# A change to a kernel

A Trainium2 kernel in Tile for eight cores. Each change is traced through the code before it is run; then its result is given, and at the end why.

## The inputs

From the reference program:

~~~python
D_MODEL = 1024
BATCH = 1
SEQ = 1024
DEPTH = 1
N_META = 16
HEAD_DIM = 64
CONV_WIDTH = D_MODEL // 4
CONV_HEADS = CONV_WIDTH // HEAD_DIM
CONV_K = 3
POOL_WIDTH = D_MODEL // 4
POOL_WINDOWS = (2, 4, 8, 16)
N_POOL_GROUPS = len(POOL_WINDOWS)
PG = POOL_WIDTH // N_POOL_GROUPS
ATTN_WIDTH = D_MODEL // 2
ATTN_HEADS = ATTN_WIDTH // HEAD_DIM
MIX_WIDTH = CONV_WIDTH + POOL_WIDTH + ATTN_WIDTH
IN_WIDTH = 3 * CONV_WIDTH + POOL_WIDTH + 3 * ATTN_WIDTH
D_FF = 4 * D_MODEL
Q_BLOCK = 128
EPS = 1e-6
SPLITS = (CONV_WIDTH, 2 * CONV_WIDTH, 3 * CONV_WIDTH,
          3 * CONV_WIDTH + POOL_WIDTH,
          3 * CONV_WIDTH + POOL_WIDTH + ATTN_WIDTH,
          3 * CONV_WIDTH + POOL_WIDTH + 2 * ATTN_WIDTH)
kernel_name = "hybrid_conv_pool_stickbreak_trunk"
_drawn_inputs = setup_float32
def setup_float32(seed: int = 0) -> dict:
    key = jax.random.key(0)
    ks = jax.random.split(key, 12)
    f32 = jnp.float32
    nrm = lambda k, s: jax.random.normal(k, s, f32)
    return {
        "x": nrm(ks[0], (BATCH, SEQ, D_MODEL)),
        "meta_tokens": nrm(ks[1], (N_META, D_MODEL)),
        "g_mix": 1.0 + 0.02 * nrm(ks[2], (DEPTH, D_MODEL)),
        "w_in": nrm(ks[3], (DEPTH, D_MODEL, IN_WIDTH)) * D_MODEL ** -0.5,
        "w_conv": nrm(ks[4], (DEPTH, CONV_K, CONV_WIDTH)) * CONV_K ** -0.5,
        "w_pool": nrm(ks[5], (DEPTH, N_POOL_GROUPS, PG, PG)) * PG ** -0.5,
        "pool_scale": 1.0 + 0.02 * nrm(ks[6], (DEPTH, POOL_WIDTH)),
        "w_out": nrm(ks[7], (DEPTH, MIX_WIDTH, D_MODEL)) * MIX_WIDTH ** -0.5,
        "g_mlp": 1.0 + 0.02 * nrm(ks[8], (DEPTH, D_MODEL)),
        "w_up": nrm(ks[9], (DEPTH, D_MODEL, D_FF)) * D_MODEL ** -0.5,
        "w_down": nrm(ks[10], (DEPTH, D_FF, D_MODEL)) * D_FF ** -0.5,
        "g_final": 1.0 + 0.02 * nrm(ks[11], (D_MODEL,)),
    }
def setup_float32(seed=0):
    import zlib
    import numpy as np
    out = dict(_drawn_inputs(seed))
    spreads = {}
    factors = {'meta_tokens': 2.744,
     'g_mix': 2.988,
     'pool_scale': 31.506,
     'g_mlp': 13.403,
     'g_final': 7.973}
    for name, (base, spread) in spreads.items():
        noise = np.random.default_rng([zlib.crc32(name.encode()), seed]).standard_normal(out[name].shape)
        drawn = base * np.exp(spread * noise) if base else spread * noise
        out[name] = __import__('jax').numpy.asarray(drawn.astype(out[name].dtype))
    for name, factor in factors.items():
        out[name] = (out[name] * factor).astype(out[name].dtype)
    return out
def setup_inputs():
    return {k: jnp.asarray(v).astype(jnp.bfloat16) for k, v in setup_float32(0).items()}
~~~

## The kernel

This version passes the check below.

~~~python
from contextlib import ExitStack
import numpy as np
import concourse.bass as bass
from concourse import mybir
from concourse.libnrt import PhysicalAddress, logical_to_physical_core_id
from concourse.masks import make_identity
from concourse.replica_groups import get_dma_mask_from_physical
F32 = mybir.dt.float32
BF = mybir.dt.bfloat16
AF = mybir.ActivationFunctionType
ALU = mybir.AluOpType
ET = mybir.EngineType
EPS = 1e-6
GROUP = [list(range(8))]
def input_shard_spec():
    return {
        "w_up": (None, None, "hbm"),
        "w_down": (None, None, "hbm"),
        "w_out": (None, None, "hbm"),
    }
def target(arm, rank):
    logical = arm.logical - arm.logical % 8 + rank
    phys = logical_to_physical_core_id(logical, arm.node_id_4)
    mask = get_dma_mask_from_physical(arm.pa.phys, phys)
    return PhysicalAddress.from_phys(phys, node_id=arm.node_id_4), mask
def pieces_of(m):
    n = -(-(16 + 128 * m) // 512)
    base, extra = divmod(m, n)
    sizes = [base + (1 if j >= n - extra else 0) for j in range(n)]
    cuts, at = [], 0
    for s in sizes:
        cuts.append((at, at + s))
        at += s
    return cuts
def kernel(tc, ins, outs):
    nc = tc.nc
    x, meta, w_in = ins["x"], ins["meta_tokens"], ins["w_in"]
    w_up, w_down, w_out = ins["w_up"], ins["w_down"], ins["w_out"]
    out = outs[0]
    V, S, G, T, Y = nc.vector, nc.scalar, nc.gpsimd, nc.tensor, nc.sync
    pid = Y.partition_id()
    par = Y.snap(pid % 2)
    opar = Y.snap(1 - par)
    pair = Y.snap(pid // 2)
    pid_t = T.partition_id()
    win = T.snap((pid_t // 2) * 1024)
    coef = np.zeros((2, 128, 5), np.float32)
    for p in range(2):
        for half in range(2):
            w = (2, 4, 8, 16)[2 * p + half]
            for c, j in enumerate((0, 1, 2, 4, 8)):
                coef[p, 64 * half : 64 * half + 64, c] = (1.0 / w if j < w else 0.0) - (j == 0)
    coef_d = nc.inline_tensor(coef.reshape(256, 5))
    es = ExitStack()
    sb = es.enter_context(tc.sbuf_pool(name="sb", bufs=1))
    ring2 = es.enter_context(tc.sbuf_pool(name="ring2", bufs=2))
    ring3 = es.enter_context(tc.sbuf_pool(name="ring3", bufs=3))
    xpool = es.enter_context(tc.sbuf_pool(name="xp", bufs=5))
    xT = sb.tile([128, 9, 8, 128], BF, name="xT")
    yr = [sb.tile([128, 8, 64], BF, name=f"yr{t}") for t in range(2)]
    ycp_o = sb.tile([128, 2, 2, 128], BF, name="ycp_o")
    hT_o = [sb.tile([128, 4, 128], BF, name=f"hT_o{t}") for t in range(2)]
    hs_o = sb.tile([128, 2], F32, name="hs_o")
    mT_o = [[sb.tile([128, 8, 128], BF, name=f"mT_o{t}{i}") for i in range(2)] for t in range(2)]
    og = [sb.tile([128, 8, 257], mybir.dt.int32, name=f"og{t}") for t in range(2)]
    with es, tc.collective(
        replica_groups=GROUP,
        shared_outs=[
            xT[:, 5:9], yr[0][:], yr[1][:], ycp_o[:], hT_o[0][:], hT_o[1][:], hs_o[:],
            *[m[:] for mt in mT_o for m in mt], og[0][:], og[1][:],
        ],
        sems=13,
    ) as cc, tc.manual_schedule():
        S_X, S_A2A, S_YCP, S_H, S_HS, S_M, S_G = 0, 1, 3, 4, 6, 7, 11
        def pair_send(dst, src, sem):
            for arm in tc.SwitchCoreId([ET.Pool]):
                pa, mask = target(arm, (arm.logical % 8) ^ 1)
                cc.remote_dma(
                    dst, src, remote_sem=cc.sems[sem], pid=pa.pnc, routing_id=pa.rid, dma_engine_mask=mask
                )
                cc.wait_inc(cc.sems[sem], bin(mask).count("1"), acquire=[dst])
        recent = []
        def load(dst, src, paced=True):
            i = Y.dma_start(out=dst, in_=src)
            if paced and len(recent) >= 3:
                tc.add_manual_dep(
                    i.ins, recent[-3].ins.name,
                    mybir.DependencyInfo(mybir.DependencyClass.Sync, mybir.DependencyReason.DATA),
                    reason="pace",
                )
            recent.append(i)
            return i
        ident = sb.tile([128, 128], BF, name="ident")
        make_identity(nc, ident[:])
        xm = sb.tile([16, 1024], BF, name="xm")
        xo = sb.tile([128, 2, 512], BF, name="xo")
        xq = x[0].rearrange("(t q p) d -> q p t d", t=2, p=128)
        own = xpool.tile([128, 1024], BF, name="xt")
        load(own[:], xq[bass.ds(pair, 1), :, 1, :].rearrange("o p d -> (o p) d"), False)
        load(
            xo[:, 1, :], xq[bass.ds(pair, 1), :, 1, bass.ds(par * 512, 512)].rearrange("o p d -> (o p) d"), False
        )
        load(xm[:], meta[:, :], False)
        xts = []
        def load_x(i):
            t_ = xpool.tile([128, 1024], BF, name="xt")
            load(t_[:], x[0, 128 * i : 128 * i + 128, :], False)
            xts.append(t_)
        load_x(0)
        prow = sb.tile([16, 128], BF, name="prow")
        load(prow[0:8, :], ins["g_mix"][0].rearrange("(a b) -> a b", b=128), False)
        load(
            prow[8:12, :], ins["g_mlp"][0].rearrange("(a b) -> a b", b=128)[bass.ds(par * 4, 4), :], False
        )
        load(prow[12:13, :], ins["pool_scale"][:, bass.ds(par * 128, 128)], False)
        load(prow[13:16, :], ins["w_conv"][0, :, bass.ds(par * 128, 128)], False)
        load_x(1)
        w_ina = w_in[0].rearrange("(a p) n -> p a n", p=128)
        wqkv = sb.tile([128, 8, 192], BF, name="wqkv")
        for c in (1, 0, 2):
            load(wqkv[:, :, 64 * c : 64 * c + 64], w_ina[:, :, bass.ds(pid * 64 + (1024 + 512 * c), 64)], False)
        load_x(2)
        load_x(3)
        wcp = [ring2.tile([128, 4, 512], BF, name="wcp") for _ in range(2)]
        for c in (2, 1, 0, 3):
            for h in range(2):
                load(
                    wcp[h][:, :, 128 * c : 128 * c + 128],
                    w_ina[:, 4 * h : 4 * h + 4, bass.ds(par * 128 + 256 * c, 128)],
                )
        cf = sb.tile([128, 5], F32, name="cf")
        load(cf[:], coef_d[:][bass.ds(par * 128, 128), :])
        wblk = sb.tile([128, 128], BF, name="wblk")
        V.memset(wblk[:], 0.0)
        for g in range(2):
            load(
                wblk[64 * g : 64 * g + 64, 64 * g : 64 * g + 64],
                ins["w_pool"][0].rearrange("g c d -> (g c) d")[bass.ds(par * 128 + 64 * g, 64), :],
            )
        load(xo[:, 0, :], xq[bass.ds(pair, 1), :, 0, bass.ds(par * 512, 512)].rearrange("o p d -> (o p) d"))
        wo = sb.tile([128, 8, 512], BF, name="wo")
        wor = w_out[0]
        for k, row in enumerate((par * 128, par * 128 + 256, opar * 128, opar * 128 + 256)):
            load(wo[:, k, :], wor[bass.ds(row, 128), :])
        for h in range(2):
            load(
                wo[:, 4 + 2 * h : 6 + 2 * h, :],
                wor[512 + 256 * h : 768 + 256 * h, :].rearrange("(a p) n -> p a n", p=128),
            )
        gf = sb.tile([128, 512], BF, name="gf")
        load(gf[:], ins["g_final"][bass.ds(par * 512, 512)].partition_broadcast(128))
        wu = [sb.tile([128, 8, 512], BF, name=f"wu{i}") for i in range(4)]
        w_upa = w_up[0].rearrange("(a p) n -> p a n", p=128)
        for i in range(4):
            for half, p_ in ((0, par), (1, opar)):
                for q in range(2):
                    load(
                        wu[i][:, 4 * half + 2 * q : 4 * half + 2 * q + 2, :],
                        w_upa[:, bass.ds(p_ * 4 + 2 * q, 2), 512 * i : 512 * i + 512],
                    )
        w_dna = w_down[0].rearrange("(a p) n -> p a n", p=128)
        wd = []
        def load_wd(i, tile_):
            p_ = par if i < 4 else opar
            for q in range(2):
                load(
                    tile_[:, 1024 * q : 1024 * q + 1024].rearrange("p (a n) -> p a n", a=2),
                    w_dna[:, bass.ds(p_ * 16 + (4 * (i % 4) + 2 * q), 2), :],
                )
            wd.append(tile_)
        for i in range(4):
            load_wd(i, sb.tile([128, 2048], BF, name=f"wd{i}"))
        mask = sb.tile([128, 128], BF, name="mask")
        G.memset(mask[:], 0.0)
        G.affine_select(
            out=mask[:], in_=mask[:], pattern=[[-1, 128]], compare_op=ALU.is_gt, fill=-30000.0, base=0,
            channel_multiplier=1,
        )
        mhalf = sb.tile([128, 8], F32, name="mhalf")
        G.memset(mhalf[:], -0.5)
        VV = sb.tile([128, 9, 64], BF, name="VV")
        G.memset(VV[:, 0, :], 0.0)
        NB = 3
        aa = [sb.tile([128, 9 * 128], BF, name=f"aa{i}") for i in range(NB)]
        for a_ in aa:
            G.memset(a_[:, 16:128], 0.0)
        mm = es.enter_context(tc.psum_pool(name="mm", bufs=3))
        pt = es.enter_context(tc.psum_pool(name="pt", bufs=2))
        pz = es.enter_context(tc.psum_pool(name="pz", bufs=2))
        pv = es.enter_context(tc.psum_pool(name="pv", bufs=1))
        ss = sb.tile([128, 6], F32, name="ss")
        rs = sb.tile([128, 6], F32, name="rs")
        def stat(i, src, n):
            junk = ring2.tile([128, 1024], BF, name="xn")
            S.activation(junk[0:n, :], src[0:n, :], AF.Square, accum_out=ss[0:n, i : i + 1])
            V.tensor_scalar(rs[0:n, i : i + 1], ss[0:n, i : i + 1], 1.0 / 1024, EPS, ALU.mult, ALU.add)
            G.tensor_tensor(rs[0:n, i : i + 1], rs[0:n, i : i + 1], mhalf[0:n, 0:1], ALU.pow)
        xgs = sb.tile([128, 4, 128], BF, name="xgs")
        stat(5, own, 128)
        stat(0, xm, 16)
        stat(1, xts[0], 128)
        xn = ring2.tile([128, 1024], BF, name="xn")
        V.tensor_scalar(xn[:, 0:512], xo[:, 1, :], rs[:, 5:6], None, ALU.mult)
        tp = pt.tile([128, 8, 128], BF, name="tp")
        for k in range(4):
            T.transpose(tp[:, k, :], xn[:, 128 * k : 128 * k + 128], ident[:])
        V.tensor_copy(xgs[:], tp[:, 0:4, :])
        inc = cc.remote_dma_broadcast_einops(
            xT[:, 5:9].rearrange("p j (h k) t -> p (j h) (k t)", h=2), xgs[:].rearrange("p k t -> p (k t)"),
            remote_sem=cc.sems[S_X], repeat="R p f -> S p R f",
        )
        cc.wait_inc(cc.sems[S_X], inc, acquire=[xT[:, 5:9]])
        def norm_tile(i):
            n = 16 if i == 0 else 128
            src = xm if i == 0 else xts[i - 1]
            xn = ring2.tile([128, 1024], BF, name="xn")
            V.tensor_scalar(xn[0:n, :], src[0:n, :], rs[0:n, i : i + 1], None, ALU.mult)
            tp = pt.tile([128, 8, 128], BF, name="tp")
            for k in range(8):
                T.transpose(tp[:, k, 0:n], xn[0:n, 128 * k : 128 * k + 128], ident[0:n, 0:n])
            V.tensor_copy(xT[:, i, :, 128 - n : 128], tp[:, :, 0:n])
        norm_tile(0)
        norm_tile(1)
        pc_p = pt.tile([128, 16], BF, name="tp")
        T.transpose(pc_p[:], prow[:], ident[0:16, 0:16])
        pc = sb.tile([128, 16], F32, name="pc")
        V.tensor_copy(pc[:], pc_p[:])
        stat(2, xts[1], 128)
        norm_tile(2)
        for k in range(8):
            V.tensor_scalar(wqkv[:, k, :], wqkv[:, k, :], pc[:, k : k + 1], None, ALU.mult)
        QT = sb.tile([64, 1024], BF, name="QT")
        KT = sb.tile([64, 1040], BF, name="KT")
        def project(t0, nt):
            if t0 == 0:
                kp = mm.tile([128, 512], F32, name="mm")
                for k in range(8):
                    T.matmul(
                        kp[0:64, 0:16], lhsT=wqkv[:, k, 64:128], rhs=xT[:, 0, k, 112:128],
                        start=(k == 0), stop=(k == 7),
                    )
                S.copy(KT[:, 0:16], kp[0:64, 0:16])
            n = 128 * nt
            qk = mm.tile([128, 512], F32, name="mm")
            for k in range(8):
                T.matmul(
                    qk[:, 0:n].rearrange("p (t n) -> p t n", t=nt), lhsT=wqkv[:, k, 0:128],
                    rhs=xT[:, 1 + t0 : 1 + t0 + nt, k, :], start=(k == 0), stop=(k == 7),
                )
            S.copy(QT[:, 128 * t0 : 128 * t0 + n], qk[0:64, 0:n])
            V.tensor_copy(KT[:, 16 + 128 * t0 : 16 + 128 * t0 + n], qk[64:128, 0:n])
            vp = mm.tile([128, 512], F32, name="mm")
            if t0 == 0:
                for k in range(8):
                    T.matmul(
                        vp[0:16, 256:320], lhsT=xT[:, 0, k, 112:128], rhs=wqkv[:, k, 128:192],
                        start=(k == 0), stop=(k == 7),
                    )
            for t in range(nt):
                for k in range(8):
                    T.matmul(
                        vp[:, 64 * t : 64 * t + 64], lhsT=xT[:, 1 + t0 + t, k, :], rhs=wqkv[:, k, 128:192],
                        start=(k == 0), stop=(k == 7),
                    )
            if t0 == 0:
                S.copy(VV[0:16, 0, :], vp[0:16, 256:320])
            S.copy(VV[:, 1 + t0 : 1 + t0 + nt, :].rearrange("p a b -> p (a b)"), vp[:, 0 : 64 * nt])
        ysrc = [sb.tile([128, 8, 64], BF, name=f"ysrc{t}") for t in range(2)]
        blocks = {}
        pieces = []
        for i in range(8):
            for b0, b1 in reversed(pieces_of(i + 1)):
                pieces.append((i, b0, b1))
        def stage_a(s):
            i, b0, b1 = pieces[s]
            diag = b1 == i + 1
            k0 = 0 if b0 == 0 else 16 + 128 * b0
            k1 = 16 + 128 * b1
            n = k1 - k0
            if diag:
                P_ = ring2.tile([128, 1041], F32, name="P")
                blocks[i] = P_
                V.memset(P_[:, k1 : k1 + 1], 1.0)
            P_ = blocks[i]
            a_ = aa[i % NB]
            z = pz.tile([128, 512], F32, name="z")
            if diag:
                T.matmul(
                    z[:, n - 128 : n], lhsT=ident[:], rhs=mask[:], start=True, stop=False, skip_group_check=True
                )
            T.matmul(
                z[:, 0:n], lhsT=QT[:, 128 * i : 128 * i + 128], rhs=KT[:, k0:k1], start=not diag, stop=True,
                skip_group_check=True,
            )
            p_ = ring2.tile([128, 512], F32, name="p")
            S.activation(p_[:, 0:n], z[:, 0:n], AF.Sigmoid, scale=-0.125)
            V.tensor_tensor_scan(
                P_[:, k0:k1][:, ::-1], p_[:, 0:n][:, ::-1], p_[:, 0:n][:, ::-1],
                1.0 if diag else P_[:, k1 : k1 + 1], ALU.mult, ALU.bypass,
            )
            if b0 == 0:
                G.tensor_tensor(a_[:, 0:16], P_[:, 1:17], P_[:, 0:16], ALU.subtract)
            kk = 16 + 128 * b0
            G.tensor_tensor(
                a_[:, 128 + 128 * b0 : 128 + 128 * b1], P_[:, kk + 1 : k1 + 1], P_[:, kk:k1], ALU.subtract
            )
        aTs = {}
        yvs = {}
        def stage_b(s):
            i, b0, b1 = pieces[s]
            lo = 0 if b0 == 0 else b0 + 1
            nb = b1 + 1 - lo
            tp = pt.tile([128, 8, 128], BF, name="tp")
            for b in range(nb):
                T.transpose(tp[:, b, :], aa[i % NB][:, 128 * (lo + b) : 128 * (lo + b) + 128], ident[:])
            aT = ring3.tile([128, 5, 128], BF, name="aT")
            S.copy(aT[:, 0:nb, :], tp[:, 0:nb, :])
            aTs[s] = aT
        def stage_c(s):
            i, b0, b1 = pieces[s]
            lo = 0 if b0 == 0 else b0 + 1
            nb = b1 + 1 - lo
            diag = b1 == i + 1
            if diag:
                yvs[i] = pv.tile([128, 64], F32, name="av")
            for b in reversed(range(nb)):
                T.matmul(
                    yvs[i][:], lhsT=aTs[s][:, b, :], rhs=VV[:, lo + b, :], start=(diag and b == nb - 1),
                    stop=(lo + b == 0),
                )
            if lo == 0:
                s0 = 2 * (i % 4)
                V.tensor_copy(
                    ysrc[i // 4][:, s0 : s0 + 2, :], yvs[i][:].unsqueeze(1).broadcast_to([128, 2, 64])
                )
        def send_y(t):
            inc = cc.remote_dma_broadcast_einops(
                yr[t][:], ysrc[t][:], remote_sem=cc.sems[S_A2A + t], rearrange="R p S f -> S p R f"
            )
            cc.wait_inc(cc.sems[S_A2A + t], inc, acquire=[yr[t][:]])
        dg = sb.tile([128, 3, 128], BF, name="dg")
        pw = sb.tile([128, 5, 128], BF, name="pw")
        ycp = sb.tile([128, 2, 2, 128], BF, name="ycp")
        cx = sb.tile([128, 2, 144], F32, name="cx")
        cs = sb.tile([128, 2, 144], BF, name="cs")
        cb = sb.tile([128, 2, 128], F32, name="cb")
        pin = sb.tile([128, 2, 144], BF, name="pin")
        xf = xT[:].rearrange("p j k t -> p (j k t)")
        def conv_weights():
            for j in range(3):
                G.tensor_scalar(dg[:, j, :], ident[:], pc[:, 13 + j : 14 + j], 1.0, ALU.mult, ALU.mult)
            for j in range(5):
                G.tensor_scalar(pw[:, j, :], wblk[:], cf[:, j : j + 1], 1.0, ALU.mult, ALU.mult)
        def scale_wcp(c):
            for k in range(8):
                w_ = wcp[k // 4][:, k % 4, 128 * c : 128 * c + 128]
                V.tensor_scalar(w_, w_, pc[:, k : k + 1], None, ALU.mult)
        def cproj(c):
            ps_ = mm.tile([128, 512], F32, name="mm")
            for k in range(8):
                w_ = wcp[k // 4][:, k % 4, 128 * c : 128 * c + 128]
                for t in range(2):
                    T.matmul(
                        ps_[:, 144 * t + 16 : 144 * t + 144], lhsT=w_,
                        rhs=xf[:, bass.ds(win + (1024 * (1 + 4 * t) + 128 * k), 128)],
                        start=(k == 0 and t == 0), stop=(k == 7), skip_group_check=True,
                    )
                    T.matmul(
                        ps_[:, 144 * t : 144 * t + 16], lhsT=w_,
                        rhs=xf[:, bass.ds(win + (1024 * 4 * t + 128 * k + 112), 16)],
                        start=False, stop=(k == 7), skip_group_check=True,
                    )
            return ps_[:, 0:288].rearrange("p (t n) -> p t n", t=2)
        def conv_a():
            S.copy(cx[:], cproj(2))
        def conv_b():
            V.tensor_mul(cs[:], cproj(1), cx[:])
        def conv_c():
            S.copy(cb[:], cproj(0)[:, :, 16:144])
        def conv_d():
            S.copy(pin[:], cproj(3))
        def conv_e():
            cvp = mm.tile([128, 512], F32, name="mm")
            cv = cvp[:, 0:256].rearrange("p (t n) -> p t n", t=2)
            for j in range(3):
                T.matmul(cv, lhsT=dg[:, j, :], rhs=cs[:, :, 14 + j : 14 + j + 128], start=(j == 0), stop=(j == 2))
            V.tensor_mul(ycp[:, 0, :, :], cv, cb[:])
            plp = mm.tile([128, 512], F32, name="mm")
            pl = plp[:, 0:256].rearrange("p (t n) -> p t n", t=2)
            for j in range(16):
                cat = 0 if j == 0 else 1 if j == 1 else 2 if j < 4 else 3 if j < 8 else 4
                T.matmul(pl, lhsT=pw[:, cat, :], rhs=pin[:, :, 16 - j : 144 - j], start=(j == 0), stop=(j == 15))
            V.tensor_scalar(ycp[:, 1, :, :], pl, pc[:, 12:13], None, ALU.mult)
        h32 = sb.tile([128, 2, 512], F32, name="h32")
        hs = sb.tile([128, 2], F32, name="hs")
        hTm = [sb.tile([128, 4, 128], BF, name=f"hTm{t}") for t in range(2)]
        def hx(t):
            hp = mm.tile([128, 512], F32, name="mm")
            for k in range(4):
                src = ycp if k < 2 else ycp_o
                T.matmul(
                    hp[:], lhsT=src[:, k % 2, t, :], rhs=wo[:, k, :], start=(k == 0), stop=(k == 3)
                )
            V.tensor_add(h32[:, t, :], hp[:], xo[:, t, :])
        yTs = {}
        def y_transpose(t):
            tp = pt.tile([128, 8, 128], BF, name="tp")
            for c in range(4):
                T.transpose(tp[:, c, :], yr[t][:, 2 * c : 2 * c + 2, :].rearrange("p a b -> p (a b)"), ident[:])
            yT = ring2.tile([128, 512], BF, name="hb")
            V.tensor_copy(yT[:], tp[:, 0:4, :].rearrange("p a b -> p (a b)"))
            yTs[t] = yT
        hbs = {}
        def h_attn(t):
            hp = mm.tile([128, 512], F32, name="mm")
            for c in range(4):
                T.matmul(
                    hp[:], lhsT=yTs[t][:, 128 * c : 128 * c + 128], rhs=wo[:, 4 + c, :],
                    start=(c == 0), stop=(c == 3),
                )
            hb = ring2.tile([128, 512], BF, name="hb")
            V.tensor_add(hb[:], hp[:], h32[:, t, :])
            V.tensor_add(h32[:, t, :], hp[:], h32[:, t, :])
            hbs[t] = hb
        def h_transpose(t):
            tp = pt.tile([128, 8, 128], BF, name="tp")
            for k in range(4):
                T.transpose(tp[:, k, :], hbs[t][:, 128 * k : 128 * k + 128], ident[:])
            for k in range(4):
                V.tensor_scalar(hTm[t][:, k, :], tp[:, k, :], pc[:, 8 + k : 9 + k], None, ALU.mult)
            pair_send(hT_o[t][:], hTm[t][:], S_H + t)
            junk = ring2.tile([128, 512], BF, name="hb")
            S.activation(junk[:], h32[:, t, :], AF.Square, accum_out=hs[:, t : t + 1])
        mT = [[sb.tile([128, 8, 128], BF, name=f"mT{t}{i}") for i in range(2)] for t in range(2)]
        def mlp_up(t, g):
            ups = [mm.tile([128, 512], F32, name="mm") for _ in range(2)]
            for half in range(2):
                for j in range(2):
                    for kk in range(4 * half, 4 * half + 4):
                        src = hTm[t] if half == 0 else hT_o[t]
                        for f in range(4):
                            T.matmul(
                                ups[j][:, 128 * f : 128 * f + 128],
                                lhsT=wu[2 * g + j][:, kk, 128 * f : 128 * f + 128], rhs=src[:, kk % 4, :],
                                start=(kk == 0 and f == 0), stop=(kk == 7), skip_group_check=True,
                            )
            for j in range(2):
                rl = ring2.tile([128, 512], F32, name="p")
                S.activation(rl[:], ups[j][:], AF.Relu)
                V.tensor_mul(
                    mT[t][g][:, 4 * j : 4 * j + 4, :].rearrange("p a b -> p (a b)"), rl[:], rl[:]
                )
            pair_send(mT_o[t][g][:], mT[t][g][:], S_M + 2 * t + g)
        r2 = sb.tile([128, 2], F32, name="r2")
        def mlp_down(t):
            dp = mm.tile([128, 512], F32, name="mm")
            for k in range(32):
                src = mT[t][k // 8] if k < 16 else mT_o[t][(k - 16) // 8]
                T.matmul(
                    dp[:], lhsT=src[:, k % 8, :], rhs=wd[k // 4][:, 512 * (k % 4) : 512 * (k % 4) + 512],
                    start=(k == 0), stop=(k == 31),
                )
            h2 = ring2.tile([128, 512], F32, name="p")
            V.scalar_tensor_tensor(h2[:], dp[:], r2[:, t : t + 1], h32[:, t, :], ALU.mult, ALU.add)
            og_s = ring2.tile([128, 257], mybir.dt.int32, name="og_s")
            junk = ring2.tile([128, 512], BF, name="hb")
            S.activation(junk[:], h2[:], AF.Square, accum_out=og_s[:, 256:257].bitcast(F32))
            V.tensor_mul(og_s[:, 0:256].bitcast(BF), h2[:], gf[:])
            inc = cc.remote_dma_broadcast_einops(
                og[t][:], og_s[:], remote_sem=cc.sems[S_G + t], repeat="R p f -> S p R f"
            )
            cc.wait_inc(cc.sems[S_G + t], inc, acquire=[og[t][:]])
        def finish(t):
            st = sb.tile([128, 4], F32, name=f"st{t}")
            stv = og[t][:, :, 256:257].rearrange("p (a b) f -> p a b f", b=2).bitcast(F32)
            V.tensor_add(st[:].unsqueeze(2), stv[:, :, 0, :], stv[:, :, 1, :])
            V.tensor_scalar(st[:], st[:], 1.0 / 1024, EPS, ALU.mult, ALU.add)
            G.tensor_tensor(st[:], st[:], mhalf[:, 0:4], ALU.pow)
            for q in range(4):
                fin = xpool.tile([128, 1024], BF, name="xt")
                for hf in range(2):
                    src = og[t][:, 2 * q + hf, 0:256].bitcast(BF)
                    if hf == 0:
                        V.tensor_scalar(fin[:, 512 * hf : 512 * hf + 512], src, st[:, q : q + 1], None, ALU.mult)
                    else:
                        S.activation(fin[:, 512 * hf : 512 * hf + 512], src, AF.Copy, scale=st[:, q : q + 1])
                Y.dma_start(out=out[0, 512 * t + 128 * q : 512 * t + 128 * q + 128, :], in_=fin[:])
        project(0, 2)
        stat(3, xts[2], 128)
        norm_tile(3)
        stat(4, xts[3], 128)
        norm_tile(4)
        stage_a(0)
        stage_a(1)
        project(2, 2)
        conv_weights()
        stage_a(2)
        stage_b(0)
        stage_a(3)
        stage_b(1)
        stage_c(0)
        project(4, 4)
        stage_a(4)
        stage_b(2)
        stage_c(1)
        stage_a(5)
        stage_b(3)
        stage_c(2)
        scale_wcp(2)
        stage_a(6)
        conv_a()
        stage_b(4)
        stage_c(3)
        stage_a(7)
        scale_wcp(1)
        conv_b()
        stage_b(5)
        stage_c(4)
        stage_a(8)
        send_y(0)
        scale_wcp(0)
        conv_c()
        stage_b(6)
        stage_c(5)
        stage_a(9)
        scale_wcp(3)
        conv_d()
        stage_b(7)
        stage_c(6)
        stage_a(10)
        conv_e()
        stage_b(8)
        stage_c(7)
        stage_a(11)
        pair_send(ycp_o[:], ycp[:], S_YCP)
        y_transpose(0)
        stage_b(9)
        stage_c(8)
        stage_a(12)
        stage_b(10)
        stage_c(9)
        stage_a(13)
        hx(0)
        h_attn(0)
        stage_b(11)
        stage_c(10)
        for i in (4, 5):
            load_wd(i, ring2.tile([128, 1041], F32, name="P")[:].bitcast(BF))
        hx(1)
        stage_b(12)
        stage_c(11)
        h_transpose(0)
        stage_b(13)
        stage_c(12)
        stage_c(13)
        send_y(1)
        for i in (6, 7):
            load_wd(i, ring2.tile([128, 4, 512], BF, name="wcp")[:].rearrange("p a n -> p (a n)"))
        mlp_up(0, 0)
        y_transpose(1)
        h_attn(1)
        h_transpose(1)
        mlp_up(0, 1)
        pair_send(hs_o[:], hs[:], S_HS)
        mlp_up(1, 0)
        mlp_up(1, 1)
        V.tensor_add(r2[:], hs[:], hs_o[:])
        V.tensor_scalar(r2[:], r2[:], 1.0 / 1024, EPS, ALU.mult, ALU.add)
        V.reciprocal(r2[:], r2[:])
        mlp_down(0)
        finish(0)
        mlp_down(1)
        finish(1)
~~~

## The check

Each version is built for the chip and then run in the instruction-level simulator with its race detector on. The run must end, and the outputs must be finite and agree with the reference within bounds. A version can fail by a data race, a semaphore race, a deadlock, NaN or inf, wrong values, a read of memory that it has not written, or a refusal by the build. The simulator fills memory that was never written with NaN and refuses most reads of bytes that still belong to an earlier tile. Tile gives a tile its slot at its first write; tiles of one tag take their slots in the order in which the code first writes them, while other ready work may be reordered; a deadlock over slots is found when the kernel is built.

## Change 1, to the kernel above

~~~diff
--- before.py
+++ after.py
@@ -17,6 +17,11 @@
         "w_up": (None, None, "hbm"),
         "w_down": (None, None, "hbm"),
         "w_out": (None, None, "hbm"),
+        "g_mlp": (None, "hbm"),
+        "pool_scale": (None, "hbm"),
+        "w_conv": (None, None, "hbm"),
+        "w_pool": (None, "hbm", None, None),
+        "g_final": ("hbm",),
     }
 def target(arm, rank):
     logical = arm.logical - arm.logical % 8 + rank
@@ -90,9 +95,30 @@
                 )
             recent.append(i)
             return i
+        warm = sb.tile([1, 1], F32, name="warm")
+        V.memset(warm[:], 0.0)
+        xts = []
+        def load_x(i):
+            t_ = xpool.tile([128, 1024], BF, name="xt")
+            load(t_[:], x[0, 128 * i : 128 * i + 128, :], False)
+            xts.append(t_)
+        load_x(0)
+        S.activation(warm[:], warm[:], AF.Sigmoid)
+        prow = sb.tile([20, 128], BF, name="prow")
+        wblk = sb.tile([128, 128], BF, name="wblk")
+        V.memset(wblk[:], 0.0)
+        gf = sb.tile([128, 512], BF, name="gf")
+        xm = sb.tile([16, 1024], BF, name="xm")
+        for dst, src in (
+            (prow[0:8, :], ins["g_mix"][0].rearrange("(a b) -> a b", b=128)),
+            (prow[8:12, :], ins["g_mlp"][0].rearrange("(a b) -> a b", b=128)),
+            (prow[12:13, :], ins["pool_scale"][:, :]),
+            (prow[13:16, :], ins["w_conv"][0]),
+            (xm[:], meta[:, :]),
+        ):
+            S.dma_start(out=dst, in_=src)
         ident = sb.tile([128, 128], BF, name="ident")
         make_identity(nc, ident[:])
-        xm = sb.tile([16, 1024], BF, name="xm")
         xo = sb.tile([128, 2, 512], BF, name="xo")
         xq = x[0].rearrange("(t q p) d -> q p t d", t=2, p=128)
         own = xpool.tile([128, 1024], BF, name="xt")
@@ -100,20 +126,7 @@
         load(
             xo[:, 1, :], xq[bass.ds(pair, 1), :, 1, bass.ds(par * 512, 512)].rearrange("o p d -> (o p) d"), False
         )
-        load(xm[:], meta[:, :], False)
-        xts = []
-        def load_x(i):
-            t_ = xpool.tile([128, 1024], BF, name="xt")
-            load(t_[:], x[0, 128 * i : 128 * i + 128, :], False)
-            xts.append(t_)
-        load_x(0)
-        prow = sb.tile([16, 128], BF, name="prow")
-        load(prow[0:8, :], ins["g_mix"][0].rearrange("(a b) -> a b", b=128), False)
-        load(
-            prow[8:12, :], ins["g_mlp"][0].rearrange("(a b) -> a b", b=128)[bass.ds(par * 4, 4), :], False
-        )
-        load(prow[12:13, :], ins["pool_scale"][:, bass.ds(par * 128, 128)], False)
-        load(prow[13:16, :], ins["w_conv"][0, :, bass.ds(par * 128, 128)], False)
+        load(prow[16:20, :], ins["g_mix"][0].rearrange("(a b) -> a b", b=128)[bass.ds(par * 4, 4), :], False)
         load_x(1)
         w_ina = w_in[0].rearrange("(a p) n -> p a n", p=128)
         wqkv = sb.tile([128, 8, 192], BF, name="wqkv")
@@ -130,12 +143,9 @@
                 )
         cf = sb.tile([128, 5], F32, name="cf")
         load(cf[:], coef_d[:][bass.ds(par * 128, 128), :])
-        wblk = sb.tile([128, 128], BF, name="wblk")
-        V.memset(wblk[:], 0.0)
         for g in range(2):
             load(
-                wblk[64 * g : 64 * g + 64, 64 * g : 64 * g + 64],
-                ins["w_pool"][0].rearrange("g c d -> (g c) d")[bass.ds(par * 128 + 64 * g, 64), :],
+                wblk[64 * g : 64 * g + 64, 64 * g : 64 * g + 64], ins["w_pool"][0, g],
             )
         load(xo[:, 0, :], xq[bass.ds(pair, 1), :, 0, bass.ds(par * 512, 512)].rearrange("o p d -> (o p) d"))
         wo = sb.tile([128, 8, 512], BF, name="wo")
@@ -147,8 +157,7 @@
                 wo[:, 4 + 2 * h : 6 + 2 * h, :],
                 wor[512 + 256 * h : 768 + 256 * h, :].rearrange("(a p) n -> p a n", p=128),
             )
-        gf = sb.tile([128, 512], BF, name="gf")
-        load(gf[:], ins["g_final"][bass.ds(par * 512, 512)].partition_broadcast(128))
+        load(gf[:], ins["g_final"][0:512].partition_broadcast(128))
         wu = [sb.tile([128, 8, 512], BF, name=f"wu{i}") for i in range(4)]
         w_upa = w_up[0].rearrange("(a p) n -> p a n", p=128)
         for i in range(4):
@@ -190,45 +199,45 @@
         pv = es.enter_context(tc.psum_pool(name="pv", bufs=1))
         ss = sb.tile([128, 6], F32, name="ss")
         rs = sb.tile([128, 6], F32, name="rs")
-        def stat(i, src, n):
+        srcs = [xm, *xts, own]
+        def stat(i):
+            n = 16 if i == 0 else 128
             junk = ring2.tile([128, 1024], BF, name="xn")
-            S.activation(junk[0:n, :], src[0:n, :], AF.Square, accum_out=ss[0:n, i : i + 1])
-            V.tensor_scalar(rs[0:n, i : i + 1], ss[0:n, i : i + 1], 1.0 / 1024, EPS, ALU.mult, ALU.add)
+            S.activation(junk[0:n, :], srcs[i][0:n, :], AF.Square, accum_out=ss[0:n, i : i + 1])
+        def rstd(i):
+            n = 16 if i == 0 else 128
+            G.tensor_scalar(rs[0:n, i : i + 1], ss[0:n, i : i + 1], 1.0 / 1024, EPS, ALU.mult, ALU.add)
             G.tensor_tensor(rs[0:n, i : i + 1], rs[0:n, i : i + 1], mhalf[0:n, 0:1], ALU.pow)
         xgs = sb.tile([128, 4, 128], BF, name="xgs")
-        stat(5, own, 128)
-        stat(0, xm, 16)
-        stat(1, xts[0], 128)
-        xn = ring2.tile([128, 1024], BF, name="xn")
-        V.tensor_scalar(xn[:, 0:512], xo[:, 1, :], rs[:, 5:6], None, ALU.mult)
-        tp = pt.tile([128, 8, 128], BF, name="tp")
-        for k in range(4):
-            T.transpose(tp[:, k, :], xn[:, 128 * k : 128 * k + 128], ident[:])
-        V.tensor_copy(xgs[:], tp[:, 0:4, :])
-        inc = cc.remote_dma_broadcast_einops(
-            xT[:, 5:9].rearrange("p j (h k) t -> p (j h) (k t)", h=2), xgs[:].rearrange("p k t -> p (k t)"),
-            remote_sem=cc.sems[S_X], repeat="R p f -> S p R f",
-        )
-        cc.wait_inc(cc.sems[S_X], inc, acquire=[xT[:, 5:9]])
+        pc = sb.tile([128, 20], F32, name="pc")
+        def params():
+            pc_p = pt.tile([128, 20], BF, name="tp")
+            T.transpose(pc_p[:], prow[:], ident[0:20, 0:20])
+            V.tensor_copy(pc[:], pc_p[:])
+        def own_tile():
+            rstd(5)
+            xn = ring2.tile([128, 1024], BF, name="xn")
+            V.tensor_scalar(xn[:, 0:512], xo[:, 1, :], rs[:, 5:6], None, ALU.mult)
+            tp = pt.tile([128, 8, 128], BF, name="tp")
+            for k in range(4):
+                T.transpose(tp[:, k, :], xn[:, 128 * k : 128 * k + 128], ident[:])
+            for k in range(4):
+                V.tensor_scalar(xgs[:, k, :], tp[:, k, :], pc[:, 16 + k : 17 + k], None, ALU.mult)
+            inc = cc.remote_dma_broadcast_einops(
+                xT[:, 5:9].rearrange("p j (h k) t -> p (j h) (k t)", h=2), xgs[:].rearrange("p k t -> p (k t)"),
+                remote_sem=cc.sems[S_X], repeat="R p f -> S p R f",
+            )
+            cc.wait_inc(cc.sems[S_X], inc, acquire=[xT[:, 5:9]])
         def norm_tile(i):
             n = 16 if i == 0 else 128
-            src = xm if i == 0 else xts[i - 1]
+            rstd(i)
             xn = ring2.tile([128, 1024], BF, name="xn")
-            V.tensor_scalar(xn[0:n, :], src[0:n, :], rs[0:n, i : i + 1], None, ALU.mult)
+            V.tensor_scalar(xn[0:n, :], srcs[i][0:n, :], rs[0:n, i : i + 1], None, ALU.mult)
             tp = pt.tile([128, 8, 128], BF, name="tp")
             for k in range(8):
                 T.transpose(tp[:, k, 0:n], xn[0:n, 128 * k : 128 * k + 128], ident[0:n, 0:n])
-            V.tensor_copy(xT[:, i, :, 128 - n : 128], tp[:, :, 0:n])
-        norm_tile(0)
-        norm_tile(1)
-        pc_p = pt.tile([128, 16], BF, name="tp")
-        T.transpose(pc_p[:], prow[:], ident[0:16, 0:16])
-        pc = sb.tile([128, 16], F32, name="pc")
-        V.tensor_copy(pc[:], pc_p[:])
-        stat(2, xts[1], 128)
-        norm_tile(2)
-        for k in range(8):
-            V.tensor_scalar(wqkv[:, k, :], wqkv[:, k, :], pc[:, k : k + 1], None, ALU.mult)
+            for k in range(8):
+                V.tensor_scalar(xT[:, i, k, 128 - n : 128], tp[:, k, 0:n], pc[:, k : k + 1], None, ALU.mult)
         QT = sb.tile([64, 1024], BF, name="QT")
         KT = sb.tile([64, 1040], BF, name="KT")
         def project(t0, nt):
@@ -351,10 +360,6 @@
                 G.tensor_scalar(dg[:, j, :], ident[:], pc[:, 13 + j : 14 + j], 1.0, ALU.mult, ALU.mult)
             for j in range(5):
                 G.tensor_scalar(pw[:, j, :], wblk[:], cf[:, j : j + 1], 1.0, ALU.mult, ALU.mult)
-        def scale_wcp(c):
-            for k in range(8):
-                w_ = wcp[k // 4][:, k % 4, 128 * c : 128 * c + 128]
-                V.tensor_scalar(w_, w_, pc[:, k : k + 1], None, ALU.mult)
         def cproj(c):
             ps_ = mm.tile([128, 512], F32, name="mm")
             for k in range(8):
@@ -379,17 +384,24 @@
             S.copy(cb[:], cproj(0)[:, :, 16:144])
         def conv_d():
             S.copy(pin[:], cproj(3))
+        psum2 = [sb.tile([128, 2, 144], BF, name=f"psum{w}") for w in (2, 4, 8)]
+        def window_sums():
+            for i, w in enumerate((1, 2, 4)):
+                src = pin if i == 0 else psum2[i - 1]
+                G.tensor_tensor(
+                    psum2[i][:, :, 2 * w - 1 : 144], src[:, :, 2 * w - 1 : 144], src[:, :, w - 1 : 144 - w], ALU.add
+                )
         def conv_e():
             cvp = mm.tile([128, 512], F32, name="mm")
             cv = cvp[:, 0:256].rearrange("p (t n) -> p t n", t=2)
             for j in range(3):
                 T.matmul(cv, lhsT=dg[:, j, :], rhs=cs[:, :, 14 + j : 14 + j + 128], start=(j == 0), stop=(j == 2))
             V.tensor_mul(ycp[:, 0, :, :], cv, cb[:])
+        def conv_f():
             plp = mm.tile([128, 512], F32, name="mm")
             pl = plp[:, 0:256].rearrange("p (t n) -> p t n", t=2)
-            for j in range(16):
-                cat = 0 if j == 0 else 1 if j == 1 else 2 if j < 4 else 3 if j < 8 else 4
-                T.matmul(pl, lhsT=pw[:, cat, :], rhs=pin[:, :, 16 - j : 144 - j], start=(j == 0), stop=(j == 15))
+            for c, (src, lag) in enumerate(((pin, 0), (pin, 1), (psum2[0], 2), (psum2[1], 4), (psum2[2], 8))):
+                T.matmul(pl, lhsT=pw[:, c, :], rhs=src[:, :, 16 - lag : 144 - lag], start=(c == 0), stop=(c == 4))
             V.tensor_scalar(ycp[:, 1, :, :], pl, pc[:, 12:13], None, ALU.mult)
         h32 = sb.tile([128, 2, 512], F32, name="h32")
         hs = sb.tile([128, 2], F32, name="hs")
@@ -485,77 +497,49 @@
                     else:
                         S.activation(fin[:, 512 * hf : 512 * hf + 512], src, AF.Copy, scale=st[:, q : q + 1])
                 Y.dma_start(out=out[0, 512 * t + 128 * q : 512 * t + 128 * q + 128, :], in_=fin[:])
+        for i in (1, 5, 0, 2, 3, 4):
+            stat(i)
+        params()
+        norm_tile(1)
+        own_tile()
+        norm_tile(0)
+        norm_tile(2)
         project(0, 2)
-        stat(3, xts[2], 128)
+        conv_weights()
         norm_tile(3)
-        stat(4, xts[3], 128)
         norm_tile(4)
         stage_a(0)
         stage_a(1)
         project(2, 2)
-        conv_weights()
         stage_a(2)
         stage_b(0)
         stage_a(3)
         stage_b(1)
         stage_c(0)
+        stage_a(4)
         project(4, 4)
-        stage_a(4)
-        stage_b(2)
-        stage_c(1)
-        stage_a(5)
-        stage_b(3)
-        stage_c(2)
-        scale_wcp(2)
-        stage_a(6)
-        conv_a()
-        stage_b(4)
-        stage_c(3)
-        stage_a(7)
-        scale_wcp(1)
-        conv_b()
-        stage_b(5)
-        stage_c(4)
-        stage_a(8)
-        send_y(0)
-        scale_wcp(0)
-        conv_c()
-        stage_b(6)
-        stage_c(5)
-        stage_a(9)
-        scale_wcp(3)
-        conv_d()
-        stage_b(7)
-        stage_c(6)
-        stage_a(10)
-        conv_e()
-        stage_b(8)
-        stage_c(7)
-        stage_a(11)
-        pair_send(ycp_o[:], ycp[:], S_YCP)
-        y_transpose(0)
-        stage_b(9)
-        stage_c(8)
-        stage_a(12)
-        stage_b(10)
-        stage_c(9)
-        stage_a(13)
-        hx(0)
-        h_attn(0)
-        stage_b(11)
-        stage_c(10)
-        for i in (4, 5):
-            load_wd(i, ring2.tile([128, 1041], F32, name="P")[:].bitcast(BF))
-        hx(1)
-        stage_b(12)
-        stage_c(11)
-        h_transpose(0)
-        stage_b(13)
-        stage_c(12)
+        fill = {
+            2: conv_a, 3: conv_b, 4: conv_d, 5: conv_c, 6: conv_e, 7: conv_f,
+            8: lambda: y_transpose(0), 9: lambda: hx(0), 10: lambda: h_attn(0), 11: lambda: hx(1),
+            12: lambda: h_transpose(0),
+        }
+        late = {5: window_sums, 6: lambda: send_y(0), 8: lambda: pair_send(ycp_o[:], ycp[:], S_YCP)}
+        for s in range(2, 14):
+            if s + 3 < 14:
+                stage_a(s + 3)
+            if s in late:
+                late[s]()
+            if s in fill:
+                fill[s]()
+            if s == 11:
+                for i in (4, 5):
+                    load_wd(i, ring2.tile([128, 1041], F32, name="P")[:].bitcast(BF))
+                for i in (6, 7):
+                    load_wd(i, ring2.tile([128, 4, 512], BF, name="wcp")[:].rearrange("p a n -> p (a n)"))
+            stage_b(s)
+            stage_c(s - 1)
         stage_c(13)
         send_y(1)
-        for i in (6, 7):
-            load_wd(i, ring2.tile([128, 4, 512], BF, name="wcp")[:].rearrange("p a n -> p (a n)"))
         mlp_up(0, 0)
         y_transpose(1)
         h_attn(1)
~~~

### Trace

1. The hunks, in order.
   - `input_shard_spec`: adds `g_mlp`, `pool_scale`, `w_conv`, `w_pool`, `g_final`, split by "hbm".
   - Head of the program: `warm`, `load_x(0)` moved up, `prow` [20,128], five `S.dma_start` calls, and earlier creation of `wblk`, `gf`, `xm`.
   - The `par` loads become whole-shard loads; `prow[16:20]` is loaded on the sync queue.
   - `stat` is split into `stat`/`rstd`; `params`, `own_tile` and `norm_tile` apply `g_mix` to `xT` and `xgs`; the scalings of `wqkv` and `wcp` go.
   - `psum2`, `window_sums` and `conv_f` replace 16 pool matmuls by 5.
   - The tail becomes a loop with `stage_a` three pieces ahead, plus `fill` and `late`; the `wd` loads for 6 and 7 move to s=11.

2. Shards. In the passing code `w_up` (None, None, "hbm") is read as columns `512 * i` for i<4, so a core sees 2048 of 4096, and `w_down` shows 512 columns per core. The split is two ways, and `wo`/`wd` pair it with `par`. Hence `g_mlp` is 512 long, which rearranges to [4,128] for `prow[8:12]`. `pool_scale` is [1,128], `w_conv[0]` is [3,128], `w_pool[0, g]` exists for g=0,1 as [64,64], and `g_final[0:512]` is the whole shard. All match their destinations and the old `par` slices. `g_mix` is unsharded, so [8,128] and `bass.ds(par * 4, 4)` both stay in bounds.

3. Is every row of `prow` written before `T.transpose(pc_p[:], prow[:], ident[0:20, 0:20])`? Rows 0-7, 8-11, 12 and 13-15 come from the scalar queue, 16-19 from the sync queue. That is 20 rows, none left over. The output is [128,20] bf16, an even unit-step run, so the paired half-word write of a 2-byte transpose, which the Trainium skill's PSUM page describes, lands each element at its own address. `pc` columns: 0-7 `g_mix`, 8-11 `g_mlp`, 12 pool, 13-15 conv, 16-19 own half of `g_mix`. The readers use `k`, `8 + k`, `12:13`, `13 + j`, `16 + k`: consistent.

4. Is `g_mix` applied exactly once? `norm_tile` writes `xT[:, i, k, ...]` times `pc[:, k]`, for i=0..4. Tiles 5..8 come from `xgs[:, k, :]` times `pc[:, 16 + k]`, where `xo[:, 1, :]` holds columns par*512 onward, so k matches row par*4+k. `wqkv` and `wcp` are no longer scaled, and both consumers, `project` and `cproj`, read only `xT`. Once each.

5. Statistics. `srcs = [xm, *xts, own]` is formed after `load_x(3)`, so indices 1-4 are `xts` and 5 is `own`. The six `stat` calls write `ss` columns 1,5,0,2,3,4 before any `rstd`. `junk` takes tag `xn` six times on two slots; each is freed by its own activation, so the scalar queue waits only on itself and on x loads that carry no pace edge. `rstd` runs on GpSimd from SBUF, which is legal there. `mhalf` is memset earlier. The GpSimd pair on one column shares partitions, so the cross-core staleness warning does not apply.

6. Does `conv_weights` before `rstd(3)` close a cycle on GpSimd? It waits for `wblk` and `cf`, loaded on the sync queue behind `wcp`. Those loads have pace edges to earlier loads only, and `wcp` slots are first use. The queue drains without GpSimd, so this only delays.

7. Window sums. w=1: `psum2[0][1:144] = pin[1:144] + pin[0:143]`. w=2: `psum2[1][3:144]` reads `psum2[0]` at 3:144 and 1:142, both written. w=4: `psum2[2][7:144]` reads `psum2[1]` at 7:144 and 3:140, written from 3. `conv_f` reads lag 2 at 14:142, lag 4 at 12:140, lag 8 at 8:136, all at or above the written starts. The lags covered are 0, 1, 2-3, 4-7, 8-15, the same classes as the old `cat`. The lowest index touched in `pin` is 8-7=1, as in the old j=15. Rounding the partial sums to bf16 is of the size of the existing bf16 roundings.

8. Pipeline order. `pieces_of` gives counts 1,1,1,2,2,2,2,3, total 14: block 3 is pieces 3-4, block 4 is 5-6, block 5 is 7-8, block 6 is 9-10, block 7 is 11-13. Does `aa[i % 3]` get overwritten before its transposes? a3 follows b0. a5 (block 4, buffer 1) at s=2 follows b1. a7 (buffer 2) at s=4 follows b2. a9 (buffer 0) at s=6 needs b4, written at s=4. a11 (buffer 1) at s=8 needs b6, written at s=6. Each reuse comes after the old reader in the code, and Tile orders it.

9. `stage_a(4)` before `project(4, 4)`: block 3 needs `QT` 384:512 and `KT` up to 528; `project(2, 2)` writes QT 256:512 and KT 272:528. Closed. a5 follows `project(4, 4)`.

10. Rings. `aT` holds at most two of three slots, since c(s-1) follows b(s). `av` has one slot, taken in block order. `P` is touched only in `stage_a`; a13 is at s=10, and the `wd` loads 4, 5 come at s=11. `wcp` is last read by `conv_c` at s=5, so loads 6, 7 at s=11 are clear. `hb` goes yT, hb, junk in order; the third slot needs yT free, which `h_attn(0)` gives at s=10.

11. Data for `fill` and `late`. cx at s=2, cs at 3, pin at 4, window sums and cb at 5, `conv_e` at 6, `conv_f` at 7, then `ycp` is sent at 8 and `hx(0)` reads `ycp_o` at 9. `send_y(0)` at s=6 needs blocks 0-3, ending with c4, written at s=5. `y_transpose(0)` is at 8, `h_attn(0)` at 10, `hx(1)` at 11, before `h_attn(1)`.

12. Across cores: exchanges occur in the order X, y0, ycp, h0, y1 on every core, each send before its own wait. Semaphore indices and counts are untouched, so no wait can be met by another increment.

13. Space: the growth is three [2,144] bf16 tiles, about 1.7 KiB, plus a few bytes. The tiles sum to about 191 KiB against roughly 208, not near the limit. PSUM pools stay 3+2+2+1=8 banks.

14. Weighing: no step left a fault open. The riskiest new access is `conv_f` reading `psum2[2]` at 8:136, closed by the write range `2 * w - 1 : 144`, which is 7:144. Next is the `aa` reuse at a9 and a11, closed by b4 and b6 standing two trips earlier. What remains is the exact meaning of "hbm" for the small inputs, whose sizes agree with every destination. The forecast is a pass.

Verdict before the run: it passes the check (chance of passing: 86 in 100).

### Result

The version passed the check.

## Why change 1 passed

A near version read memory that it had not written, or went out of bounds:

~~~text
concourse.bass_interp.WorkerFailure: Worker process crashed during simulation: 1 (exit code 1), 2 (exit code 1), 3 (exit code 1), 4 (exit code 1), 5 (exit code 1), 6 (exit code 1), 7 (exit code 1), 8 (exit code 1)
Worker 1 raised RuntimeError: Attempt to read data for sbuf tensor pin_260 (id: 64) accessed memory that's uninitialized
(The other workers' errors are in this exception's `raised`, and on stderr.)
~~~

From that version to this one:

~~~diff
--- before.py
+++ after.py
@@ -524,5 +524,5 @@
             12: lambda: h_transpose(0),
         }
-        late = {4: window_sums, 6: lambda: send_y(0), 8: lambda: pair_send(ycp_o[:], ycp[:], S_YCP)}
+        late = {5: window_sums, 6: lambda: send_y(0), 8: lambda: pair_send(ycp_o[:], ycp[:], S_YCP)}
         for s in range(2, 14):
             if s + 3 < 14:
~~~

The place where this version could most easily have broken is the read of `pin` by `window_sums`. Its first pass takes `src = pin` and reads columns 1 to 143 and 0 to 142, so `pin` must be fully written by then. Its writer is `conv_d`, with `S.copy(pin[:], cproj(3))`, placed at trip 4 by `fill = {2: conv_a, 3: conv_b, 4: conv_d, ...}`.

In each trip `late[s]()` is called before `fill[s]()`. With `late = {4: window_sums, ...}`, the near version writes the read of `pin` ahead of the copy in trip 4. Tile takes dependencies from the order in which the code states accesses, so that read had no earlier writer to wait for. The message names this tensor: "sbuf tensor pin_260 ... accessed memory that's uninitialized", on worker 1, and it lists all eight workers as crashed. The only line that differs is the key.

With key 5 the order is `conv_d` at trip 4, `window_sums` at trip 5, `conv_f` at trip 7. The reads of `psum2` then follow their writes, and they stay inside the written ranges, which start at columns 1, 3 and 7, while `conv_f` begins at 14, 12 and 8. The deciding rule comes from the code's call order, confirmed by the message.

On a chip. No chip run of this version is shown, and a pass in the simulator leaves that open.

The trace in hindsight. Step 11 decided it with "pin at 4, window sums and cb at 5", which is the order that the near version lacked. It did not say that `late` runs before `fill` within a trip, the reason why one key mattered, and step 14 ranked the `psum2` column range and the `aa` reuse above it. Step 12 gives the call order rightly but takes a declaration for a wait in "the order X, y0, ycp, h0, y1 on every core, each send before its own wait": `cc.wait_inc` by default only declares a count and holds no engine itself, and later accesses of the `acquire` buffers wait. Step 7's "The lowest index touched in `pin` is 8-7=1" holds only for what reaches the output of `conv_f`: `window_sums` also reads column 0 of `pin`. Step 13's "about 191 KiB" is given without its sum. Step 2's reading of the "hbm" split was inferred from sizes; the pass settles that doubt.

To carry over. When a block becomes a loop driven by tables of calls, check within each trip which table is called first, and that every buffer read by one table's entry was written in an earlier trip or earlier in that trip.
